# A change to a kernel

A Trainium2 kernel in Tile. Each change is traced through the code before it is run; then its result is given, and at the end why.

## The inputs

From the reference program:

~~~python
D_MODEL = 1024
BATCH = 1
SEQ = 512
DEPTH = 1
SSM_HEADS = 16
SSM_HEAD_DIM = 64
SSM_WIDTH = SSM_HEADS * SSM_HEAD_DIM
SSM_GROUPS = 2
SSM_STATE = 128
SSM_CONV = 4
SSM_CHUNK = 256
SSM_CONV_WIDTH = SSM_WIDTH + 2 * SSM_GROUPS * SSM_STATE
MLA_HEADS = 8
MLA_Q_RANK = 384
MLA_KV_RANK = 256
MLA_NOPE_DIM = 128
MLA_ROPE_DIM = 64
MLA_V_DIM = 128
MLA_WIDTH = MLA_HEADS * MLA_V_DIM
MIX_WIDTH = SSM_WIDTH + MLA_WIDTH
ATTN_BLOCK = 128
ROPE_THETA = 10000.0
IN_SPLITS = (SSM_WIDTH, SSM_CONV_WIDTH, SSM_HEADS, MLA_Q_RANK, MLA_KV_RANK, MLA_ROPE_DIM)
IN_WIDTH = sum(IN_SPLITS)
PEER_HEADS = 8
PEER_N_KEYS = 128
PEER_N_EXPERTS = PEER_N_KEYS ** 2
PEER_HALF_DIM = 128
PEER_TOPK = 16
PEER_TOKEN_BLOCK = 128
DEEPNORM_ALPHA = (2.0 * DEPTH) ** 0.25
DEEPNORM_BETA = (8.0 * DEPTH) ** -0.25
NORM_EPS = 1e-5
kernel_name = 'hybrid_ssd_mla_peer_block'
~~~

The reference program's inputs, by name, type and shape:

~~~text
x: float32 [1, 512, 1024]
ln_in_g: float32 [1024]
ln_in_b: float32 [1024]
w_in: float32 [1, 1024, 3280]
conv_w: float32 [1, 4, 1536]
conv_b: float32 [1, 1536]
dt_bias: float32 [1, 16]
a_log: float32 [1, 16]
d_skip: float32 [1, 16]
ssm_norm_g: float32 [1, 1024]
q_norm_g: float32 [1, 384]
w_q_b: float32 [1, 384, 1536]
kv_norm_g: float32 [1, 256]
w_kv_b: float32 [1, 256, 2048]
w_out: float32 [1, 2048, 1024]
ln_mix_g: float32 [1, 1024]
ln_mix_b: float32 [1, 1024]
w_query: float32 [1, 1024, 2048]
sub_keys: float32 [1, 8, 2, 128, 128]
u_table: float32 [1, 16384, 1024]
v_table: float32 [1, 16384, 1024]
ln_ffn_g: float32 [1, 1024]
ln_ffn_b: float32 [1, 1024]
~~~

## The kernel

This version passes the check below. Parts that the changes do not touch are left out, as marked.

~~~python
import math
from contextlib import ExitStack
import ml_dtypes
import numpy as np
import concourse.bass as bass
import concourse.tile as tile
from concourse import mybir
from concourse._compat import with_exitstack
F32 = mybir.dt.float32
F32R = mybir.dt.float32r
F16 = mybir.dt.float16
BF16 = mybir.dt.bfloat16
I32 = mybir.dt.int32
U32 = mybir.dt.uint32
AF = mybir.ActivationFunctionType
OP = mybir.AluOpType
AX = mybir.AxisListType
PSUM = bass.MemoryType.PSUM
DRAM = bass.MemoryType.DRAM
S = 512
D = 1024
NB = 4
EPS = 1e-5
ALPHA = 2.0 ** 0.25
NEG = -1.0e30
SCALE = 192.0 ** -0.5
NT = 384
UA = 64
UB = 16
UG = UA + UB
NX = NT - UG
NU = 320
ND = NU // 32
PIECES = 3
FIRST = 44
KEEP = 47
MORE = 12
REST = 8
LEAD = KEEP + MORE + REST
PRE = 88
AHEAD = 76
GAP = max(0, PRE - LEAD - 1)
UROWS = 6
RES = 3
LASTC = 120
T_U = 3.45
T_Q = 6.3
ROWS = 5
GP = 4
ENDU = 9
WV = 0.86
BESIDE = 32
BSTEP = 25
GST = (1, 3, 5, 7)
LOWA = (*range(2, 32, 2), 34)
SCB = 6
GSC = 2.0 ** 14
BIG = 1.5 * 2.0 ** 26
GG = 48 - UG // 8
C_COS, C_SIN, C_PQ, C_END = 0, 512, 1024, 1152
T_TRI, T_DK, T_RK, T_END = 0, 128, 256, 384
P_CW, P_CB, P_LG, P_LB, P_QG, P_KG, P_SG, P_END = 0, 48, 60, 68, 76, 79, 81, 89
@with_exitstack
def tile_block(ctx: ExitStack, tc: tile.TileContext, I, out):
    nc = tc.nc
    ctx.enter_context(tc.manual_schedule())
    V, A, T, G = nc.vector, nc.scalar, nc.tensor, nc.gpsimd
    opened = []
    def pool(name, bufs=1, **kw):
        p = tc.alloc_tile_pool(name=name, bufs=bufs, **kw)
        opened.append(p)
        return p
    def close(*ps):
        for p in ps:
            opened.remove(p)
            p.release()
    def mm3(ps, lh, ll, rh, rl, start, stop):
        T.matmul(ps, lh, rh, start=start, stop=False)
        T.matmul(ps, lh, rl, start=False, stop=False)
        T.matmul(ps, ll, rh, start=False, stop=stop)
    def chain(*gs):
        for g in gs:
            yield from g
    class Stream:
        def __init__(self, p, name, srcs, shape, raw=2, la=1, lo=None, bufs=None):
            self.bufs = bufs or la + 1
            self.held, self.hold, self.place, self.xr = (), None, {}, None
            self.lo = lo or (lambda n: V)
            self.p, self.name, self.srcs, self.shape, self.rawb, self.la = p, name, srcs, shape, raw, la
            self.raw, self.hi, self.w, self.nl, self.nh, self.ns, self.ha = {}, {}, {}, 0, 0, 0, 0
        def loads(self, m):
            while self.nl < min(m, len(self.srcs)):
                if self.rawb == 4 and self.nl % 4 == 3:
                    t = self.xr.tile(self.shape, F32, name=self.name + "rx", bufs=1)
                else:
                    t = self.p.tile(self.shape, F32, name=self.name + "r", bufs=3)
                t = t[:, :self.srcs[self.nl].shape[-1]]
                nc.sync.dma_start(t, self.srcs[self.nl])
                self.raw[self.nl] = t
                self.nl += 1
        def tiles(self, n, k):
            if n in self.place:
                return self.place[n][k]
            if k == 0 and self.ha and n % 4 == 3:
                return self.xp.tile(self.shape, F32R, name=self.name + "hx", bufs=1)
            p, x, nb = (self.hold, str(n), 1) if n in self.held else (self.p, "", self.bufs)
            return p.tile(self.shape, F32R, name=self.name + "hl"[k] + x, bufs=nb)
        def his(self, m):
            while self.nh < min(m, len(self.srcs)):
                n = self.nh
                self.loads(n + 1)
                r = self.raw[n]
                h = self.tiles(n, 0)[:, :r.shape[-1]]
                A.activation(h, r, AF.Copy)
                self.hi[n] = h
                self.nh += 1
        def splits(self, m):
            while self.ns < min(m, len(self.srcs)):
                n = self.ns
                self.his(n + 1 + self.ha)
                r, h = self.raw.pop(n), self.hi.pop(n)
                l = self.tiles(n, 1)[:, :r.shape[-1]]
                if beside[0]:
# ... lines 124 to 128 left out
                self.ns += 1
                if self.xr and n % 4 == 3:
                    self.rawb = 4
                self.loads(n + 1 + self.rawb)
        def get(self, n):
            self.w.pop(n - 1, None)
            self.splits(n + 1 + self.la)
            return self.w[n]
    def rsqrt(p, v, shape, tag):
        a = p.tile(shape, F32, name=tag + "a", bufs=2)
        b = p.tile(shape, F32, name=tag + "b", bufs=2)
        y = p.tile(shape, F32, name=tag + "y", bufs=2)
        V.tensor_scalar(a.bitcast(U32), v.bitcast(U32), 1, None, op0=OP.logical_shift_right)
        V.tensor_scalar(y.bitcast(U32), a.bitcast(U32), -1.0, float(0x5F3759DF), op0=OP.mult, op1=OP.add)
        for _ in range(3):
            V.scalar_tensor_tensor(a, y, -0.5, y, op0=OP.mult, op1=OP.mult)
            V.tensor_tensor(b, a, v, op=OP.mult)
            V.scalar_tensor_tensor(y, b, 1.5, y, op0=OP.add, op1=OP.mult)
        return y
    def sqrt_rs(p, v, shape, tag, eps):
        h, q, y, a = (p.tile(shape, F32, name=tag + n) for n in "hqya")
        A.activation(q, v, AF.Sqrt, bias=eps)
        V.tensor_scalar(h, v, EPS, -0.5, op0=OP.add, op1=OP.mult)
        V.reciprocal(y, q)
        V.tensor_tensor(a, y, y, op=OP.mult)
        V.tensor_tensor(a, a, h, op=OP.mult)
        V.scalar_tensor_tensor(y, a, 1.5, y, op0=OP.add, op1=OP.mult)
        return y
    def sqrt_chain(p, mv, tag, out, eps):
        h, q, a, y = (p.tile([128, 1], F32, name=tag + n) for n in "hqay")
        A.activation(q, mv[:, 1:2], AF.Sqrt, bias=eps)
        V.tensor_scalar(h, mv[:, 1:2], EPS, -0.5, op0=OP.add, op1=OP.mult)
        yield
        V.reciprocal(y, q)
        yield
        V.scalar_tensor_tensor(a, y, h, y, op0=OP.mult, op1=OP.mult)
        yield
        V.scalar_tensor_tensor(y, a, 1.5, y, op0=OP.add, op1=OP.mult)
        out.append(y)
        yield
    def norm_chain(p, mv, tag, out):
        v = [p.tile([128, 1], F32, name=tag + n, bufs=2) for n in "vhay"]
# ... lines 171 to 177 left out
        for _ in range(3):
# ... lines 179 to 181 left out
            V.scalar_tensor_tensor(y, a, 1.5, y, op0=OP.add, op1=OP.mult)
        out.append(y)
        yield
    def bn(p, t, tag):
        st = p.tile([128, 2, 6], F32, name=tag + "st", bufs=2)
        mv = p.tile([128, 2], F32, name=tag + "mv", bufs=2)
        for i in range(2):
            V.bn_stats(st[:, i], t[:, i * 512:(i + 1) * 512])
            yield
        V.bn_aggr(mv, st.rearrange("p a b -> p (a b)"))
        yield mv
    def norm_stats(p, t, tag):
        for mv in bn(p, t, tag):
            pass
        o = []
        for _ in norm_chain(p, mv, tag, o):
            pass
        return mv, o[0]
    cs2 = pool("cs2", side="right")
    C = cs2.tile([128, C_END], F32, name="C")
    PAR = cs2.tile([128, P_END], F32, name="PAR")
    HR = cs2.tile([128, 48], F32, name="HR")
    ident = cs2.tile([128, 128], F32, name="ident")
    cosT = C[:, C_COS:C_COS + 512]
    sinT = C[:, C_SIN:C_SIN + 512]
    nub = cs2.tile([128, 512], BF16, name="nub")
    def rows(t, i):
        nc.sync.dma_start(t, bass.AP(tensor=I["rows"].tensor, offset=I["rows"].offset + i * D,
                                       ap=[[0, 128], [D, 2], [1, D]]))
    def row1(t, i):
        G.dma_start(t, bass.AP(tensor=I["rows"].tensor, offset=I["rows"].offset + i * D, ap=[[0, 128], [1, D]]))
    dram = pool("dram", space=DRAM)
    xsp = dram.tile([NB, 128, D], F32, name="xsp")
    gsp = dram.tile([NT // 32, 128, 128, 32], F32, name="gsp")
    acd = dram.tile([64, 128], F32, name="acd")
    ixd = dram.tile([UB, 128], I32, name="ixd")
    hbd = dram.tile([128, UB], F32, name="hbd")
    asp = dram.tile([PRE - KEEP, 128, NU], F32, name="asp")
    wst = pool("wst")
    zx = pool("zx")
    zt = zx.tile([128, NB, D], F32, name="zt")
    xs = [zx.tile([128, NB, 512], F32, name=f"xs{e}") for e in range(2)]
    hp = pool("hp")
    HH = hp.tile([128, 8, S], F32R, name="HH")
    HL = hp.tile([128, 8, S], F32R, name="HL")
    wk = pool("wk")
    CT = wk.tile([128, T_END], F32, name="CT")
    tri = CT[:, T_TRI:T_TRI + 128]
    ntm = wk.tile([128, 128], BF16, name="ntm")
    ones = wk.tile([128, 128], F32, name="ones")
    xres = pool("xres")
    XH = xres.tile([128, NB, D], F32, name="XH")
    psA = pool("psA", bufs=4, space=PSUM)
    psB = pool("psB", bufs=4, space=PSUM)
    pa = lambda: psA.tile([128, 512], F32, name="pa")
    pb = lambda: psB.tile([128, 512], F32, name="pb")
# ... lines 238 to 257 left out
    def item():
        cnt[0] += 1
        return win.get(cnt[0] - 1)
    for b in range(NB):
        nc.sync.dma_start(XH[:, b], I["x"][b * 128:(b + 1) * 128, :])
    nc.sync.dma_start(ident, I["idn"])
    nc.sync.dma_start(PAR, I["fpar"])
    win.loads(2)
    nc.sync.dma_start(CT, I["cst1"])
    nc.sync.dma_start(C, I["cst"])
    nc.sync.dma_start(HR, bass.AP(tensor=I["hrow"].tensor, offset=I["hrow"].offset, ap=[[0, 128], [1, 48]]))
    win.loads(3)
    nc.sync.dma_start(ntm, I["cb"][:, 0:128])
    nc.sync.dma_start(nub, I["cb"][:, 512:1024])
    V.memset(ones, 1.0)
    eps = lnp.tile([128, 1], F32, name="eps")
    V.memset(eps, EPS)
    mv4 = lnp.tile([128, NB, 2], F32, name="mv4")
    w0 = lnp.tile([128, 1], F32, name="w0")
# ... lines 277 to 280 left out
    for p in range(2):
        bs = slice(2 * p, 2 * p + 2)
        for b in (2 * p, 2 * p + 1):
            st6 = lnp.tile([128, 2, 6], F32, name="st6", bufs=2)
# ... lines 285 to 287 left out
        nm = lnp.tile([128, 2], F32, name="nm", bufs=2)
# ... lines 289 to 304 left out
    for k in range(8):
        ht = lnp.tile([128, S], F32, name="ht", bufs=3)
        pl, pg = PAR[:, P_LB + k:P_LB + k + 1], PAR[:, P_LG + k:P_LG + k + 1]
        A.activation(ht, PS8[k], AF.Identity, bias=pl, scale=pg)
# ... lines 309 to 317 left out
    def proj_k(ps, hl, k):
        h, l = (z.rearrange("p (k c) -> p k c", k=8)[:, k] for z in hl)
        mm3(ps, h, l, HH[:, k], HL[:, k], k == 0, k == 7)
# ... lines 321 to 336 left out
    btok = ssd.tile([128, NB, 2, 128], F32, name="btok")
    bcT = ssd.tile([128, 4, S], F32, name="bcT")
    qlh = lat.tile([128, 3, S], F32R, name="qlh")
    qll = lat.tile([128, 3, S], F32R, name="qll")
    kvh = lat.tile([128, 2, S], F32R, name="kvh")
    kvl = lat.tile([128, 2, S], F32R, name="kvl")
    kpe = [lat.tile([128, S], F32R, name=f"kpe{i}") for i in range(2)]
    kd = wk.tile([128, S], F32, name="kd")
    def proj(i):
        if i < 2:
            return two[i]
        hl = item()
        ps = pa()
        for k in range(8):
            proj_k(ps, hl, k)
        return ps
    cu, co = {}, {}
    def conv_a(i, ps):
        c = i - 1
        u = wk.tile([128, S + 3], F32, name="cu", bufs=2)
        a = wk.tile([128, S], F32, name="ca", bufs=3)
        V.memset(u[:, 0:3], 0.0)
        A.activation(u[:, 3:], ps, AF.Copy)
        w = lambda t: PAR[:, P_CW + c * 4 + t:P_CW + c * 4 + t + 1]
        V.tensor_scalar(a, u[:, 0:S], w(0), PAR[:, P_CB + c:P_CB + c + 1], op0=OP.mult, op1=OP.add)
        for t in range(1, 4):
            V.scalar_tensor_tensor(a, u[:, t:t + S], w(t), a, op0=OP.mult, op1=OP.add)
        cu[i] = a
    def conv_b(i):
        a = cu.pop(i)
        if i <= 4:
            o = bcT[:, i - 1]
        else:
            o = wk.tile([128, S], F32, name="co", bufs=2)
        A.activation(o, a, AF.Silu)
        co[i] = o
    def conv_c(i):
        o = co.pop(i)
        if i in (3, 4):
            return
        ps = pb()
        for c in range(NB):
            T.transpose(ps[:, c * 128:(c + 1) * 128], o[:, c * 128:(c + 1) * 128], ident)
        pv = ps.rearrange("p (c t) -> p c t", c=NB)
        if i <= 2:
            A.activation(btok[:, :, i - 1, :], pv, AF.Copy)
        else:
            A.activation(xs[(i - 5) // 4][:, :, (i - 5) % 4 * 128:((i - 5) % 4 + 1) * 128], pv, AF.Copy)
    de_ = {}
    def decay_rows(n):
        if n < 8:
            t = de_[n] = ssw.tile([128, 8, 128], F32, name="de", bufs=4)
            G.dma_start(t.rearrange("p h l -> p (h l)"),
                        acd[n * 8:(n + 1) * 8].rearrange("h l -> (h l)")[None, :].to_broadcast([128, 1024]))
    dtt = ssw.tile([128, NB, 16], F32, name="dtt")
    nac = ssw.tile([128, NB, 16], F32, name="nac")
    eac = ssw.tile([128, NB, 16], F32, name="eac")
    dec_s = ssw.tile([128, NB, 16], F32, name="decs")
    cdec = ssw.tile([128, NB, 16], F32, name="cdec")
    aa = ssw.tile([128, NB, 16], F32, name="aa")
    ssq = lat.tile([128, NB, 2], F32, name="ssq")
    def dt_prep():
# ... lines 399 to 401 left out
        t = [ssw.tile([128, NB, 16], F32, name=f"dp{i}") for i in range(5)]
        nA = ssw.tile([128, 16], F32, name="nA")
# ... lines 404 to 428 left out
        acT = wk.tile([128, S + 3], F32, name="cu", bufs=2)[0:64, 0:128]
# ... lines 430 to 440 left out
        A.activation(f(eac), f(nac), AF.Exp, scale=-1.0)
# ... lines 442 to 446 left out
    def ssd_cb(c):
        sl = slice(c * 128, (c + 1) * 128)
        pc = pb()
        for e in range(2):
            T.matmul(pc[:, e * 128:(e + 1) * 128], bcT[:, e, sl], bcT[:, 2 + e, sl], start=True, stop=True)
        cbT = SD["cb"] = ssw.tile([128, 2, 128], F32, name="cbT")
        A.activation(cbT.rearrange("p a b -> p (a b)"), pc[:, :256], AF.Copy)
    def ssd_a(c, g):
        de = de_[c * 2 + g]
        for h in range(8):
            hh = g * 8 + h
            A.activation(de[:, h], de[:, h], AF.Exp, bias=nac[:, c, hh:hh + 1])
        V.tensor_tensor(de, de, SD["cb"][:, g:g + 1].to_broadcast([128, 8, 128]), op=OP.mult)
    def ssd_m(c, g):
        de = de_[c * 2 + g]
        V.tensor_tensor(de, de, ntm[:, None, :].to_broadcast([128, 8, 128]), op=OP.add)
    def ssd_x(c):
        xdt = SD["xdt"] = ssw.tile([128, D], F32, name="xdt")
        sh = [128, 8, 64]
        for g in range(2):
            hs = slice(g * 8, g * 8 + 8)
            V.tensor_tensor(hb(xdt)[:, hs], hb(xs[g][:, c]), dtt[:, c, hs, None].to_broadcast(sh), op=OP.mult)
        if c < NB - 1:
            xdw = SD["xdw"] = ssw.tile([128, D], F32, name="xdw")
            V.tensor_tensor(hb(xdw), hb(xdt), dec_s[:, c, :, None].to_broadcast([128, 16, 64]), op=OP.mult)
        for g in range(2):
            V.tensor_tensor(hb(xs[g][:, c]), hb(xs[g][:, c]),
                            HR[:, 32 + g * 8:40 + g * 8, None].to_broadcast(sh), op=OP.mult)
    def ssd_off(c):
        if c:
            for g in range(2):
                po = pb()
                T.matmul(po, bcT[:, 2 + g, c * 128:(c + 1) * 128], prev[0][:, g * 512:(g + 1) * 512],
                         start=True, stop=True)
                yo = wk.tile([128, S + 3], F32, name="cu", bufs=2)[:, :512]
                V.tensor_tensor(hb(yo), hb(po), eac[:, c, g * 8:(g + 1) * 8, None].to_broadcast([128, 8, 64]), op=OP.mult)
                V.tensor_tensor(xs[g][:, c], xs[g][:, c], yo, op=OP.add)
# ... lines 484 to 496 left out
    def ssd_s(c):
        nxt = ssw.tile([128, D], F32, name="prev", bufs=2)
        if c:
            V.tensor_tensor(hb(nxt), hb(prev[0]), cdec[:, c, :, None].to_broadcast([128, 16, 64]), op=OP.mult)
        for g in range(2):
            pS = pb()
            T.matmul(pS, btok[:, c, g], SD["xdw"][:, g * 512:(g + 1) * 512], start=True, stop=True)
            if c:
                V.tensor_tensor(nxt[:, g * 512:(g + 1) * 512], nxt[:, g * 512:(g + 1) * 512], pS, op=OP.add)
            else:
                A.activation(nxt[:, g * 512:(g + 1) * 512], pS, AF.Copy)
        prev[0] = nxt
    def gate_mul(c, e, eng):
        eng.tensor_tensor(xs[e][:, c], xs[e][:, c], zt[:, c, e * 512:(e + 1) * 512], op=OP.mult)
    def gate(c, e):
        if e == 0:
            gate_mul(c, e, V)
        t = wk.tile([128, S], F32, name="co", bufs=2) if e == 0 else ml.tile([128, S], F32, name="rp")
        A.activation(t, xs[e][:, c], AF.Square, accum_out=ssq[:, c, e:e + 1])
    def gate2():
        v = lat.tile([128, NB], F32, name="gv")
        V.tensor_tensor(v, ssq[:, :, 0], ssq[:, :, 1], op=OP.add)
        V.tensor_scalar(v, v, 1.0 / 1024, EPS, op0=OP.mult, op1=OP.add)
        a, b, rs = (lat.tile([128, NB], F32, name="rq" + i) for i in "aby")
# ... lines 521 to 532 left out
    def y_tr(k):
        e, ks = k // 4, slice(k % 4 * 128, (k % 4 + 1) * 128)
        ps = psT.tile([128, 512], F32, name="pt")
        for c in range(NB):
            T.transpose(ps[:, c * 128:(c + 1) * 128], xs[e][:, c, ks], ident)
        if k == 4:
            XL[1] = zx.tile([128, NB, 512], F32R, name="xs0")
        g = PAR[:, P_SG + k:P_SG + k + 1]
        pv = ps.rearrange("p (c t) -> p c t", c=NB)
        h = ZH[:, :, k * 128:(k + 1) * 128]
        A.activation(h, pv, AF.Copy, scale=g)
        V.scalar_tensor_tensor(XL[e][:, :, ks], pv, g, h, op0=OP.mult, op1=OP.subtract)
    def rope(pool_, px, prot, tag, bufs):
        a = pool_.tile([128, S], F32, name=tag, bufs=bufs)
        V.tensor_tensor(a, px, cosT, op=OP.mult)
        V.tensor_tensor(prot, prot, sinT, op=OP.mult)
        V.tensor_tensor(a, a, prot, op=OP.add)
        return a
    def k_rope():
        p1, p2 = pb(), pb()
        T.matmul(p1, CT[0:64, T_DK:T_DK + 128], kd[0:64], start=True, stop=True)
        T.matmul(p2, CT[0:64, T_RK:T_RK + 128], kd[0:64], start=True, stop=True)
        kr = rope(wk, p1, p2, "co", 2)
        A.activation(kpe[0], kr, AF.Copy)
        V.tensor_tensor(kpe[1], kr, kpe[0], op=OP.subtract)
# ... lines 558 to 591 left out
    def do(n):
        for f, *a in work[n]:
            f(*a)
    qraw = {}
    sqs, lrs = {}, {}
    def lat_a(i):
        m = 3 if i == 15 else 2
        ps = pb()
        for b in range(NB):
            T.matmul(ps[:, b:b + 1], sqs[i][:, b * 128:(b + 1) * 128], ones[:, 0:1], start=True, stop=True)
        v = lat.tile([128, NB], F32, name="lv", bufs=2)
        V.tensor_scalar(v, ps[:, 0:NB], 1.0 / (128 * m), EPS, op0=OP.mult, op1=OP.add)
        rs = rsqrt(lat, v, [128, NB], "ls")
        dg = wk.tile([128, S], F32, name="co", bufs=2)
        for b in range(NB):
            V.tensor_scalar(dg[:, b * 128:(b + 1) * 128], ident, rs[:, b:b + 1], None, op0=OP.mult)
        lrs[i] = dg
    def lat_b(i):
        ps = pb()
        T.matmul(ps, ones, lrs[i], start=True, stop=True)
        lo, hi, g0, oh, ol = (0, 3, P_QG, qlh, qll) if i == 15 else (3, 5, P_KG, kvh, kvl)
        for m in range(lo, hi):
            V.scalar_tensor_tensor(qraw[m], qraw[m], PAR[:, g0 + m - lo:g0 + m - lo + 1], ps,
                                   op0=OP.mult, op1=OP.mult)
            A.activation(oh[:, m - lo], qraw[m], AF.Copy)
            V.tensor_tensor(ol[:, m - lo], qraw[m], oh[:, m - lo], op=OP.subtract)
    for i in range(13, 18):
# ... lines 619 to 621 left out
        q = qraw[i - 13] = wk.tile([128, S], F32, name="qr", bufs=5)
        A.activation(q, ps, AF.Copy)
        sqs[i] = wk.tile([128, S], F32, name="ca", bufs=3)
# ... lines 625 to 656 left out
    XL = [mix.tile([128, NB, 512], F32R, name="xl"), None]
    MH = mix.tile([128, 8, S], F32R, name="MH")
    ML = mix.tile([128, 8, S], F32R, name="ML")
    def mixk(k, b):
        if k < 8:
            return ZH[:, b, k * 128:(k + 1) * 128], XL[k // 4][:, b, k % 4 * 128:(k % 4 + 1) * 128]
        return MH[:, k - 8, b * 128:(b + 1) * 128], ML[:, k - 8, b * 128:(b + 1) * 128]
# ... lines 664 to 666 left out
    pu = lambda: psU.tile([128, 512], F32, name="pu")
    ml = pool("ml", side="right")
    pp = pu
    pt3 = [ml.tile([128, 256], F32R, name=f"pt3{j}") for j in range(2)]
# ... lines 671 to 673 left out
    def evac(ps, h, l):
        A.activation(h, ps, AF.Copy)
        V.tensor_tensor(l, ps, h, op=OP.subtract)
    def pair(nm, w=S, bufs=2):
        return (ml.tile([128, w], F32R, name=nm + "h", bufs=bufs), ml.tile([128, w], F32R, name=nm + "l", bufs=bufs))
    def q_pe(p):
# ... lines 680 to 684 left out
        qx = ml.tile([128, S], F32, name="qx")
# ... lines 686 to 694 left out
        q2 = [ml.tile([128, S], F32R, name=f"q2{e}", bufs=2) for e in range(2)]
        qp = [ml.tile([128, S], F32R, name="qp" + n) for n in "hl"]
# ... lines 697 to 702 left out
    def v_proj(p):
        wh, wl = item()
        vh = ml.tile([128, NB, 256], F32R, name="vh", bufs=2)
        vl = ml.tile([128, NB, 256], F32R, name="vl", bufs=2)
# ... lines 707 to 720 left out
    pt = lambda: psT.tile([128, 512], F32, name="pt")
# ... lines 722 to 728 left out
        A.activation(QN[h][0], ps, AF.Copy, scale=SCALE)
# ... lines 730 to 739 left out
    def scores(h, qb):
        n = max(256, 128 * (qb + 1))
        qs = slice(qb * 128, (qb + 1) * 128)
        ps = psT.tile([128, 512], F32, name="pt")
# ... lines 744 to 748 left out
        mx = ml.tile([128, 1], F32, name="mx", bufs=4)
        P = ml.tile([128, n], F32, name=f"P{qb}", bufs=2)
        V.tensor_tensor_reduce(P, ps[:, :n], nub[:, 512 - n:], -1.0, 3.0e38, OP.add, OP.min, mx)
        PT[h, qb] = (P, mx)
    def p_exp(h, qb):
        P, mx = PT[h, qb]
        sm = ml.tile([128, 1], F32, name="sm", bufs=4)
        A.activation(P, P, AF.Exp, bias=mx, scale=-1.0, accum_out=sm)
        PT[h, qb] = (P, sm)
    def p_scale(h, qb):
        P, sm = PT[h, qb]
        n = 128 * (qb + 1)
        V.reciprocal(sm, sm)
        if qb > 1 and h < 7:
            A.activation(P[:, :n], P[:, :n], AF.Copy, scale=sm)
        else:
            V.tensor_scalar(P[:, :n], P[:, :n], sm, None, op0=OP.mult)
        PT[h, qb] = P
    TT = {}
    def p_tr(h, kb):
        ps = psT.tile([128, 512], F32, name="pt")
# ... lines 770 to 780 left out
    def p_v(h, kb):
        vh, vl = vv[h // 2]
        hs = slice((h % 2) * 128, (h % 2) * 128 + 128)
        if kb == 0:
            MO[h] = psO.tile([128, 512], F32, name="po")
        th, tl, q0 = TT.pop((h, kb))
        mm3(MO[h][:, q0:], vh[:, kb, hs], vl[:, kb, hs], th, tl, kb == 0, kb == 3)
        if kb == 3:
            evac(MO.pop(h), MH[:, h], ML[:, h])
    def w_out_mm(acc, b, k, hl):
        for e in range(2):
            cs = slice(e * 512, (e + 1) * 512)
            mm3(acc[b, e], *mixk(k, b), hl[0][:, cs], hl[1][:, cs], k == 0, k == 15)
    def w_out_step(acc, bl, k):
        hl = item()
        for b in bl:
            w_out_mm(acc, b, k, hl)
# ... lines 798 to 809 left out
    for st in range(39):
# ... lines 811 to 845 left out
        if st == GST[3] + 8:
            ZH = zx.tile([128, NB, D], F32R, name="zt")
# ... lines 848 to 857 left out
    px = lambda: psX.tile([128, 512], F32, name="px")
    pw = lambda: psW.tile([128, 512], F32, name="pw")
    xt = pool("xt", side="right")
    XT = xt.tile([128, 16, S], F32R, name="XT")
    XTH, XTL = XT[:, :8], XT[:, 8:]
    spare = lambda c0: XT[:, :, c0:c0 + 64].bitcast(F32)
    wide = lambda z: z.rearrange("p (a b) -> p a b", b=64)
    scl = xt.tile([128, 1], F32, name="scl")
    one = xt.tile([128, NU - NX], F32, name="one")
    V.memset(one, 1.0)
    ix3 = xt.tile([128, 128], I32, name="ix3")
    g3 = xt.tile([128, 128], F32, name="g3")
    G0 = xt.tile([128, NT // 32 - ND, 8, 32], F32, name="G0")
    lnq = pool("lnq", side="right")
    ROW = lnq.tile([128, 2, D], F32, name="ROW")
    ident = lnq.tile([128, 128], F32, name="ident")
# ... lines 874 to 876 left out
    def load_h(b):
        hres[b] = lnq.tile([128, D], F32, name="hres", bufs=3)
        nc.sync.dma_start(hres[b], xsp[b])
    def ln_mix(b, acc):
        t = lnq.tile([128, D], F32, name="xm", bufs=3)
        for e in range(2):
            cs = slice(e * 512, (e + 1) * 512)
            V.scalar_tensor_tensor(t[:, cs], hres[b][:, cs], ALPHA, acc[b, e], op0=OP.mult, op1=OP.add)
        mv, rs = norm_stats(lnq, t, "lm")
        V.scalar_tensor_tensor(t, t, mv[:, 0:1], ROW[:, 0], op0=OP.subtract, op1=OP.mult)
        V.scalar_tensor_tensor(t, t, rs, ROW[:, 1], op0=OP.mult, op1=OP.add)
        nc.sync.dma_start(xsp[b], t)
        return t
    def xt_block(b, t):
        bs = slice(b * 128, (b + 1) * 128)
        for e in range(2):
            ps = px()
            for k in range(4):
                T.transpose(ps[:, k * 128:(k + 1) * 128], t[:, (e * 4 + k) * 128:(e * 4 + k + 1) * 128], ident)
            pv_ = ps.rearrange("p (k c) -> p k c", k=4)
            oh, ol = XTH[:, e * 4:e * 4 + 4, bs], XTL[:, e * 4:e * 4 + 4, bs]
            A.activation(oh, pv_, AF.Copy)
            V.tensor_tensor(ol, pv_, oh, op=OP.subtract)
    sc, qT = {}, {}
    def w_query_fm(m):
# ... lines 902 to 911 left out
        if m < 16:
            qT[m] = rq.tile([128, S], F32, name="qT", bufs=2)
            A.activation(qT[m], ps, AF.Copy)
    def sub_scores(m):
        q = qT.pop(m)
        if m % 4 == 0 and m:
            load_sk(m // 4 + 1)
        ps = px()
        for b in range(NB):
            bs = slice(b * 128, (b + 1) * 128)
            T.matmul(ps[:, bs], q[:, bs], SK[m // 4][:, m % 4], start=True, stop=True)
        sc[m] = rq.tile([128, NB, 128], F32, name="sc", bufs=SCB)
        A.activation(sc[m].rearrange("p a b -> p (a b)"), ps, AF.Copy)
    def top16(src, w, val, idx):
# ... lines 926 to 930 left out
        for b in range(NB):
            t2.append(rt.tile([128, 128], F32, name="t2", bufs=4)[:, :w])
# ... lines 933 to 938 left out
    IJG = {}
    late_c = []
    def stage1(m):
        yield top16(sc.pop(m), 128, TV4[:, :, m], TI4[:, :, m])
        h = m // 2
        if m % 2:
            cand = rt.tile([128, NB, 88], F32, name="cand")
            for c0, a0, na, w in ((0, 0, 1, 16), (16, 1, 3, 8), (40, 4, 12, 4)):
                sh = [128, NB, na, w]
                (V if m == 15 else G).tensor_tensor(
                    cand[:, :, c0:c0 + na * w].rearrange("p h (a b) -> p h a b", a=na),
                    TV4[:, :, m - 1, a0:a0 + na, None].to_broadcast(sh),
                    TV4[:, :, m, None, 0:w].to_broadcast(sh), op=OP.add)
            late_c.append((cand, h))
        if late_c and (m % 2 == 0 or m == 15):
            cand, h = late_c.pop()
            yield (0.7 if m == 15 else 0.0) + top16(cand, 88, TS4[:, :, h], PO4[:, :, h])
    def decode(p, TS, PO, TI, ia, blocks, nb):
        f4 = lambda z: z.rearrange("p b h k -> p (b h k)")
        g4 = lambda z: z.rearrange("p b h k -> p (b h) k")
        d = p.tile([128, nb, 8, 16], F32, name="dd")
        V.tensor_tensor(g4(d), g4(TS), g4(TS)[:, :, 0:1].to_broadcast([128, nb * 8, 16]), op=OP.subtract)
        sm_ = lambda n, dt=F32: p.tile([128, nb * 128], dt, name=n)
        p3, p2, pf, b1 = sm_("p3", U32), sm_("p2", U32), sm_("pf"), sm_("b1")
        a1, af, sm = p3.bitcast(F32), p2.bitcast(F32), b1[:, :nb * 8]
        abf = p.tile([128, nb, 2, 128], F16, name="abf")
        ti = p.tile([128, 2, 8, 16, 2], F16, name="tif", bufs=2)
        pos = f4(PO)
        ab = lambda e: abf[:, :, e]
        v4 = lambda z: z.rearrange("p (b k) -> p b k", b=nb)
        V.tensor_scalar(p3, pos, 3, None, op0=OP.logical_shift_right)
        V.tensor_scalar(p2, pos, 2, None, op0=OP.logical_shift_right)
# ... lines 971 to 977 left out
        V.tensor_copy(ab(0), v4(af))
        V.tensor_tensor(a1, a1, b1, op=OP.min)
        V.tensor_scalar(b1, af, 0.0, 8.0, op0=OP.is_equal, op1=OP.mult)
        V.tensor_tensor(pf, pf, a1, op=OP.subtract)
# ... lines 982 to 986 left out
        for b in range(nb):
            o = IJG[blocks[b]] = ijp.tile([128, 3, 8, 16], F32, name="ijg", bufs=3) if b < 3 else p.tile([128, 3, 8, 16], F32, name="ijg3")
# ... lines 989 to 991 left out
        for b in (2, 0, 1, 3):
# ... lines 993 to 995 left out
            eq = p.tile([128, 16, 16, 16], F16, name="eq")
# ... lines 997 to 1002 left out
            if b != 3:
                ti = p.tile([128, 2, 8, 16, 2], F16, name="tif", bufs=2)
# ... lines 1005 to 1014 left out
            if b == 3:
                ijg = IJG.pop(3)
                f = lambda z: z.rearrange("p h k -> p (h k)")
                V.scalar_tensor_tensor(ix3, f(ijg[:, 0]), 128.0, f(ijg[:, 1]), op0=OP.mult, op1=OP.add)
                V.tensor_copy(g3, f(ijg[:, 2]))
                yield 0.5
    def stage2():
        yield from decode(rt2, TS4, PO4, TI4, iaE, (0, 1, 2, 3), 4)
    GT, UR = {}, {}
    done = []
    def ug_index(tmp):
        ijg = IJG[2]
# ... lines 1027 to 1037 left out
    def ug_fetch(n):
        if n < UG:
            UR[n] = ug.tile([128, D], F32, name="urow", bufs=UROWS)
            ap = UR["ix"][:, n:n + 1] if n < UA else UR["ixb"][:, n - UA:n - UA + 1]
            G.indirect_dma_start(out=UR[n], out_offset=None, in_=I["u"],
                                 in_offset=bass.IndirectOffsetOnAxis(ap=ap, axis=0))
    def ug_dots():
# ... lines 1045 to 1047 left out
        for n in range(UG):
            r = UR.pop(n)
            V.scalar_tensor_tensor(r, r, 1.0, UR["xp"], op0=OP.mult, op1=OP.mult,
                                   accum_out=hd[:, n:n + 1] if n < UA else hb[:, n - UA:n - UA + 1])
# ... lines 1052 to 1098 left out
    def g_head(b):
        ijg = IJG.pop(b)
        ps = pw()
        for x, e in enumerate((1, 2, 0)):
            T.transpose(ps[:, x * 128:(x + 1) * 128], ijg[:, e].rearrange("p h k -> p (h k)"), ident)
        jT = ijp.tile([128, 64, 2], F16, name="jT", bufs=2)
        gT = ijp.tile([128, 64, 2, 2], F16, name="gT")
        rT = ijp.tile([128, 8, 4, 2], F32, name="rT", bufs=2)
# ... lines 1107 to 1111 left out
    def digits():
        dT = ijp.tile([128, 2, 64, 2], F16, name="dT")
        i = GT["ps"][0][:, 2]
        x = B1.rearrange("p a b c -> p (a b c)").bitcast(F32)[:, :128].rearrange("p (k c) -> p k c", c=2)
        V.tensor_scalar(x, i, -3.5, BIG, op0=OP.add, op1=OP.add)
        V.tensor_scalar(dT[:, 0], x, -BIG, None, op0=OP.add)
        V.tensor_tensor(dT[:, 1], i, dT[:, 0], op=OP.subtract)
        GT["d"] = dT
    def g_low():
        pr, b = GT.pop("ps")
        _, gT, rT = GT[b]
        x = B1.rearrange("p a b c -> p (a b c)").bitcast(F32)[:, :64].rearrange("p (n k c) -> p n k c", n=8, c=2)
        V.scalar_tensor_tensor(gT[:, :, 1], pr[:, 1], GSC, gT[:, :, 0], op0=OP.mult, op1=OP.subtract)
        even = lambda e: gT[:, :, e].rearrange("p (n r k) c -> p n r k c", n=8, r=2)[:, :, 0]
        V.tensor_scalar(x, even(0), 1.0e-9, None, op0=OP.max)
        V.reciprocal(x, x)
        V.tensor_tensor(rT, x, even(1), op=OP.mult)
    def build_g():
        AT = gb.tile([128, 32, 16, 2], F16, name="tens")
        BT = gb.tile([128, 32, 16, 2], F16, name="units")
        def half(n):
            k0 = n % 16 * 4
            for z, it, w, e in ((AT, iotaE[:, 0:128:8], 16, 0), (B1, iotaE[:, 0:8], 8, 1)):
                b = [128, 32, w, 2]
                V.tensor_tensor(z, it[:, None].to_broadcast(b),
                                GT["d"][:, e, k0:k0 + 32, None].to_broadcast(b), op=OP.is_equal)
        def gates(n, m):
            k = slice(n % 8 * 4, n % 8 * 4 + (m - n) * 4)
            b = [128, (m - n) * 4, 2, 8, 2]
            gT = GT[n // 16][1][:, n % 16 * 4:n % 16 * 4 + (m - n) * 4]
            V.tensor_tensor(BT[:, k].rearrange("p k (e i) c -> p k e i c", e=2), B1[:, k, None].to_broadcast(b),
                            gT[:, :, :, None].to_broadcast(b), op=OP.mult)
        def hot(n):
            jT, _, rT = GT[n // 16]
            m = n % 16
            oj = gb.tile([128, 4, 128, 2], F16, name="oj", bufs=2)
# ... lines 1148 to 1150 left out
            g = ga.tile([128, 4, 16, 16, 2], F16, name="g", bufs=2)
# ... lines 1152 to 1169 left out
        for n in range(48):
            if n == BSTEP:
                next(dots)
            least[0] = 2 if n > 37 and n % 3 != 1 else 1
            b, g = divmod(n, 16)
            oj, og = nxt
            lump = 0.0
            if n < 47:
                m = n + 1
                if m % 8 == 0 or m == GG:
                    gates(m, GG if m // 8 == GG // 8 and m < GG else m // 8 * 8 + 8)
                    lump += 0.7
                nxt = hot(m)
                if m % 8 == 7 and m < 47:
                    half(m + 1)
                    lump += 1.15
            if g % 4 == 0:
                stg = gs[(n // 4 + 1) % 2].tile([128, 128, 32], F32, name="stg")
# ... lines 1188 to 1197 left out
            if g % 4 == 3:
                k = n // 4
                if k < ND:
                    done.append(min(FIRST, un[0] // 4 * 4))
                    late.append((n + 2, k, stg))
                    e = [done[k] + (128 - done[k]) * x // PIECES for x in range(PIECES + 1)]
                    stores.extend((gsp[k][:, x:y], stg[:, x:y]) for x, y in zip(e, e[1:]))
                else:
                    A.activation(G0[:, k - ND], stg[:, 0:8], AF.Copy)
                    e = [8 + 120 * x // PIECES for x in range(PIECES + 1)]
                    stores.extend((gsp[k][:, x:y], stg[:, x:y]) for x, y in zip(e, e[1:]))
            while stores:
                nc.scalar.dma_start(*stores.pop(0))
                if n < 47:
                    break
            if late and late[0][0] <= n:
                _, k, z = late.pop(0)
                acts = ALL[0][:, :done[k], k * 32:k * 32 + 32]
                V.tensor_tensor(acts, acts, z[:, :done[k]], op=OP.mult)
                lump += 0.15 + done[k] * 0.034
            if b < 2:
                if g == 9:
# ... lines 1220 to 1236 left out
    def pump(g, us):
        bal[0] = min(bal[0] + us, us)
        while bal[0] > 0:
            c = next(g, None)
            if c is None:
                bal[0] = 0.0
                return False
            bal[0] -= c
        return True
    acc = {(b, e): px() if b == 0 else pw() for b in range(3) for e in range(2)}
    for k in range(10):
        w_out_step(acc, (0, 1, 2), k)
        if k == 1:
            V.memset(scl, 1.0)
            rows(ROW, 2)
            nc.sync.dma_start(ident, I["idn"])
            for b in range(3):
                load_h(b)
# ... lines 1255 to 1257 left out
    for b in range(NB):
        for k in range(10, 16):
            w_out_mm(acc3 if b == 3 else acc, b, k, held[k])
            if k == 13 and b >= 2:
                xt_block(b - 2, xm[b - 2])
            if k == 14 and b == 3:
                xt_block(2, xm[2])
        if b < 3:
# ... lines 1266 to 1278 left out
    ALL = [aps[0].tile([128, FIRST, NU], F32, name="acts")]
    out_ = pool("aout")
    an = [0]
    ACT = {}
    sizes = (KEEP, MORE, REST)
    away = []
    prepared = [0]
    def act_tile():
        n, k = an[0] % LEAD, 0
        while n >= sum(sizes[:k + 1]):
            k += 1
        if k >= len(aps) or an[0] >= LEAD + prepared[0]:
            return None
        an[0] += 1
        if n < FIRST:
            return ALL[0][:, n]
        return aps[k].tile([128, NU], F32, name="act", bufs=sizes[k] - (0 if k else FIRST))
    def end_tile():
        while an[0] % LEAD < FIRST:
            an[0] += 1
        return act_tile().bitcast(F32R)
    def more_act(p):
        aps.append(p)
        refill()
    def refill():
        while away:
            t = act_tile()
            if t is None:
                return
            c = away.pop(0)
            G.dma_start(t, asp[c - KEEP])
            ACT[c] = t
    UO = {}
    def u_half(c, e, psum=None):
# ... lines 1313 to 1317 left out
        if e:
            del UO[c]
            t = None if away else act_tile()
            if t is not None:
                ACT[c] = t
                A.activation(t[:, :NX], ps, AF.Gelu)
                A.activation(t[:, NX:], one, AF.Copy)
            else:
                t = out_.tile([128, NU], F32, name="aout", bufs=3)
                A.activation(t[:, :NX], ps, AF.Gelu)
                A.activation(t[:, NX:], one, AF.Copy)
                nc.sync.dma_start(asp[c - KEEP], t)
                away.append(c)
    def u_chunk(c, psum=None):
        for e in range(2):
            u_half(c, e, psum)
# ... lines 1334 to 1342 left out
    ident = ijp.tile([128, 128], F32, name="ident")
    nc.sync.dma_start(ident, I["idn"])
    iotaE = ijp.tile([128, 128, 2], F16, name="iotaE")
    nc.sync.dma_start(iotaE.rearrange("p a b -> p (a b)"), I["ch"][:, 0:256])
    rt = pool("rt", side="right")
    TS4 = rt.tile([128, NB, 8, 16], F32, name="ts")
    PO4 = rt.tile([128, NB, 8, 16], U32, name="po")
    TV4 = rt.tile([128, NB, 16, 16], F32, name="tv")
    TI4 = rt.tile([128, NB, 16, 16], U32, name="ti")
    rq = pool("rq")
    SK = {}
    def load_sk(q):
        if q < 4:
            SK[q] = rq.tile([128, 4, 128], F32, name="SK", bufs=2)
            nc.sync.dma_start(SK[q].rearrange("p a b -> p (a b)"), I["skT"][:, q * 512:(q + 1) * 512])
    load_sk(0)
    load_sk(1)
    tm = [0.0, 0.0]
    least = [0]
    def step_u():
        e = len(UO)
        u_half(un[0], e)
        un[0] += e
        tm[0] += T_U / 2
        if not e and lo_on[0] is V and not beside[0]:
            tm[1] += 1.2
    un = [uc]
    def drive(fill):
        n = 0
        while True:
            if (tm[0] <= tm[1] and len(aps) == 1 or n < least[0]) and un[0] < (PRE - RES if len(aps) > 1 else AHEAD):
                step_u()
                n += 1
                continue
            c = next(fill, None)
            if c is None:
                return
            tm[1] += c
            n = 0
    fill = iter(())
    for m in range(17):
# ... lines 1384 to 1389 left out
        if m:
            fill = chain(fill, stage1(m - 1))
            tm[1] = max(tm[1], tm[0] - 3.0)
        while tm[1] < tm[0] + T_Q:
            c = next(fill, None)
            if c is None:
# ... lines 1396 to 1405 left out
    UR["ix"] = ijp.tile([128, UA], I32, name="uix")
    UR["ixb"] = ijp.tile([128, UB], I32, name="uixb")
    UR["hd"] = ijp.tile([128, UA], F32, name="uhd")
    UR["hdb"] = ijp.tile([128, UB], F32, name="uhdb")
    UR["g"] = ijp.tile([UG, 128], F32, name="ugw")
    rt2 = pool("rt2")
    iaE = rt2.tile([128, 16, 16], F16, name="iaE")
    nc.sync.dma_start(iaE.rearrange("p a b -> p (a b)"), I["ch"][:, 256:512])
    lo_on[0] = V
    close(psX)
    psG = pool("psG", space=PSUM)
    UR["xp"] = psG.tile([128, D], F32, name="xp")
# ... lines 1418 to 1421 left out
    gb.tile([128, 24], F32, name="edge")
# ... lines 1423 to 1425 left out
    UR["w"] = gb.tile([UG, 128], F32, name="uw")
    UR["m"] = gb.tile([UG, 2], F32, name="um")
    B1 = gb.tile([128, 32, 8, 2], F16, name="unit")
# ... lines 1429 to 1431 left out
    GS = [-1, 0, 0]
    def gather():
# ... lines 1434 to 1438 left out
        row = lambda s: (gp2 if s % ROWS < 3 else gp4).tile([128, D], F32, name="row", bufs=3 if s % ROWS < 3 else ROWS - 3)
        hd = gp3.tile([128, 128], F32, name="hd")
        ac = gp2.tile([128, D], F32, name="ac")
        V.tensor_scalar(wide(ac), x3, ALPHA, None, op0=OP.mult)
        R = {}
        yield 0.1
        def fetch(s):
            if s < 256:
                R[s] = row(s)
                G.indirect_dma_start(out=R[s], out_offset=None, in_=I["u"] if s < 128 else I["v"],
                                     in_offset=bass.IndirectOffsetOnAxis(ap=ix3[:, s % 128:s % 128 + 1], axis=0))
# ... lines 1450 to 1455 left out
        for s in range(256):
# ... lines 1457 to 1459 left out
            fetch(s + ROWS - 1)
            r = R.pop(s)
            if s < 128:
                V.scalar_tensor_tensor(wide(r), wide(r), 1.0, x3, op0=OP.mult, op1=OP.mult, accum_out=hd[:, s:s + 1])
# ... lines 1464 to 1481 left out
        close(gp4, gp2, gp3)
    vst = pool("vst")
    aps.append(pool("act3"))
    win.xr = pool("wsr")
    fill = gather()
    next(fill)
    gt = {}
    open_ = lambda c: sum(d <= c for d in done)
    def load_g(q):
        if 2 <= q < 32 and q not in gt:
            gt[q] = vst.tile([128, NT // 32, 4, 32], F32, name="gt", bufs=2)
            nb = open_(q * 4)
            part = lambda b0, b1: more_g.append((q, b0, b1))
            if nb < ND:
                part(ND, NT // 32)
            if nb:
                part(0, nb if nb < ND else NT // 32)
    more_g = []
    def step_g():
        if more_g:
            q, b0, b1 = more_g.pop(0)
            m = min(b1, b0 + GP)
            nc.sync.dma_start(gt[q][:, b0:m], gsp[b0:m, :, q * 4:q * 4 + 4, :].rearrange("b j i t -> j b i t"))
            if m < b1:
                more_g.insert(0, (q, m, b1))
            elif more_g and m - b0 + more_g[0][2] - more_g[0][1] <= GP:
                step_g()
    for q in range(2):
        load_g(q)
    while more_g:
        step_g()
# ... lines 1513 to 1520 left out
    va = [[psV.tile([128, 512], F32, name=f"va{b}{e}") for e in range(2)] for b in range(3)]
    PP = {}
    pend, last = [], {}
    def v_prep(c):
        load_g(c // 4)
        if c % 4 == 0:
            load_g(c // 4 + 1)
        step_g()
        a = ACT.pop(c)
        P = vst.tile([128, NT], F32, name="P", bufs=2)
        nb = open_(c)
        if nb:
            V.tensor_tensor(P[:, :nb * 32].rearrange("p (b t) -> p b t", t=32), a[:, :nb * 32].rearrange("p (b t) -> p b t", t=32),
                            gt[c // 4][:, :nb, c % 4, :], op=OP.mult)
        if nb < ND:
            A.activation(P[:, nb * 32:NU], a[:, nb * 32:], AF.Copy)
        A.activation(P[:, NU:].rearrange("p (b t) -> p b t", t=32), G0[:, :, c] if c < 8 else gt[c // 4][:, ND:, c % 4, :], AF.Copy)
        if c > 8 and c % 4 == 3:
            gt.pop(c // 4)
        prepared[0] += 1
        return P
    def v_sb(c, nm):
        if c > LASTC:
            t = end_tile()
            if nm == "Ph":
                x = end_tile()
                last[c] = x[:, 128:256]
                return ((t[:, :256], 0, 256), (x[:, :128], 256, NT))
            return ((t[:, :256], 0, 256), (last.pop(c), 256, NT))
        return ((vst.tile([128, NT], F32R, name=nm, bufs=3), 0, NT),)
    def v_hi(c, P):
        Ph = v_sb(c, "Ph")
        for t, a, b in Ph:
            A.activation(t, P[:, a:b], AF.Copy)
        pend.append((c, P, Ph))
    def v_lo():
        if pend:
            c, P, Ph = pend.pop()
            Pl = v_sb(c, "Pl")
            for (t, a, b), (h, _, _) in zip(Pl, Ph):
                V.tensor_tensor(t, P[:, a:b], h, op=OP.subtract)
            blk = lambda z: [t[:, i:i + 128] for t, a, b in z for i in range(0, b - a, 128)]
            PP[c] = (blk(Ph), blk(Pl))
    def v_mm(b, c, hl, es=(0, 1)):
        Ph, Pl = PP[c]
        h, l = hl
        for e in es:
            cs = slice(e * 512, (e + 1) * 512)
            T.matmul(va[b][e], Ph[b], h[:, cs], start=c == 0, stop=False)
            T.matmul(va[b][e], Ph[b], l[:, cs], start=False, stop=False)
        for e in es:
            cs = slice(e * 512, (e + 1) * 512)
            T.matmul(va[b][e], Pl[b], h[:, cs], start=False, stop=c == 127)
    def v_chunk(c):
        v_lo()
        P = v_prep(c + 2)
        if uc == 128:
            v_hi(c + 2, P)
        hl = item()
        if uc < 128:
            v_hi(c + 2, P)
        for b in range(3):
            v_mm(b, c, hl)
    vc = 0
    uc = un[0]
    for c in range(2):
        while uc < PRE - 1 + c:
            u_chunk(uc)
            uc += 1
            if uc > un[0] + 2:
                pump(fill, 2.3)
        v_hi(c, v_prep(c))
# ... lines 1593 to 1596 left out
    def dots_to():
        if not GS[1]:
            GS[1:] = units() - ENDU, GS[0]
        want = 253 - max(0.0, (256 - GS[2]) * (units() - ENDU) / GS[1])
        more = True
        while more and GS[0] < want:
            more = pump(fill, 0.1)
        return more
    while vc <= LASTC:
        w = 1.0
        if uc == 128 and not win.place:
            i0 = len(items) - 127 + LASTC
            xv = [XT[:, 2 * j:2 * j + 2].rearrange("p a b -> p (a b)") for j in range(8)]
            win.place = {i0 + j: (xv[2 * j], xv[2 * j + 1]) for j in range(4)}
        refill()
        if uc < 128 and vc >= GAP:
            u_chunk(uc)
            uc += 1
            w = 2.0
            if GS[0] >= 0 and more:
                more = dots_to()
        v_chunk(vc)
# ... lines 1619 to 1621 left out
        else:
            more = more and dots_to()
            if more and units() < ENDU:
                more = pump(fill, 2.6)
            if not more and fin is None:
                fin = pool("fin", side="right")
                R2 = fin.tile([128, 2, D], F32, name="R2")
                for i in range(2):
                    row1(R2[:, i], 4 + i)
                xr = [fin.tile([128, D], F32, name=f"xr{b}") for b in range(3)]
                for b in range(3):
                    G.dma_start(xr[b], xsp[b])
    held = {}
    for c in range(LASTC + 1, 128):
        v_lo()
        if c + 2 < 128:
# ... lines 1638 to 1640 left out
    def ln_out(b):
        t = xr[b]
        st = fin.tile([128, 2, 6], F32, name="fst", bufs=2)
        mv = fin.tile([128, 2], F32, name="fmv", bufs=2)
# ... lines 1645 to 1657 left out
        for i, _ in enumerate(ch):
            yield
            if b == 2 and i in (0, 1):
                cs = ce[i]
                V.scalar_tensor_tensor(t[:, cs], t[:, cs], mv[:, 0:1], R2[:, 0, cs], op0=OP.subtract, op1=OP.mult)
                yield
        rs = o[0]
        for e in range(2):
# ... lines 1666 to 1670 left out
            V.scalar_tensor_tensor(t[:, cs], t[:, cs], rs, R2[:, 1, cs], op0=OP.mult, op1=OP.add)
            (nc.scalar if b == 2 and e else nc.sync).dma_start(out[b * 128:(b + 1) * 128, cs], t[:, cs])
    A.activation(xr[2], xr[2], AF.Copy, scale=ALPHA)
    w0 = fin.tile([128, 1], F32, name="w0")
    epf = fin.tile([128, 1], F32, name="epf")
    V.memset(epf, EPS)
    A.activation(w0, xr[2][:, 0:1], AF.Square)
    A.activation(w0, w0, AF.Sqrt, bias=epf)
# ... lines 1679 to 1690 left out
def _host(inp):
# ... lines 1692 to 1717 left out
    cb[:, 0:512] = np.tile(np.where(le, 0, NEG), 4)
# ... lines 1719 to 1731 left out
    c[:, C_COS:C_COS + 512] = np.tile(np.cos(ang).T.astype(f), (4, 1))
    c[:, C_SIN:C_SIN + 512] = np.tile(np.concatenate([-np.sin(ang).T, np.sin(ang).T]).astype(f), (2, 1))
# ... lines 1734 to 1737 left out
    for p in range(4):
# ... lines 1739 to 1742 left out
        vvv = wkv[:, :, p, :, 128:].reshape(2, 128, 256).transpose(1, 0, 2).reshape(128, 512)
        parts.append(np.concatenate([t[:, 2], vvv, t[:, 0], kk[:, 0], t[:, 1], kk[:, 1]], 1))
    o["wqkv"] = np.stack(parts)
    o["wo"] = a["w_out"][0].reshape(16, 128, 1024)
# ... lines 1747 to 1754 left out
def kernel(**inputs):
    import concourse.bacc as bacc
    from concourse.bass_utils import run_bass_kernel_spmd
    arrays = _host(inputs)
    nc = bacc.Bacc("TRN2", target_bir_lowering=False, num_devices=1, dynamic_dma_scratch_size=4096)
    ins = {k: nc.dram_tensor(k, v.shape, mybir.dt.from_np(v.dtype), kind="ExternalInput").ap() for k, v in arrays.items()}
    out = nc.dram_tensor("out_0_dram", (S, D), F32, kind="ExternalOutput").ap()
    with tile.TileContext(nc) as tc:
        tile_block(tc, ins, out)
    r = run_bass_kernel_spmd(nc, [arrays], core_ids=[0])
    return r.results[0]["out_0_dram"].reshape(1, S, D)
~~~

## The check

Each version is built for the chip and then run in the instruction-level simulator with its race detector on. The run must end, and the outputs must be finite and agree with the reference within bounds. A version can fail by a data race, a semaphore race, a deadlock, NaN or inf, wrong values, a read of memory that it has not written, or a refusal by the build. The simulator fills memory that was never written with NaN and refuses most reads of bytes that still belong to an earlier tile. Tile gives a tile its slot at its first write; tiles of one tag take their slots in the order in which the code first writes them, while other ready work may be reordered; a deadlock over slots is found when the kernel is built.

## Change 1, to the kernel above

~~~diff
--- before.py
+++ after.py
@@ -35,7 +35,7 @@
 FIRST = 44
 KEEP = 47
 MORE = 12
-REST = 8
+REST = 1
 LEAD = KEEP + MORE + REST
 PRE = 88
 AHEAD = 76
@@ -46,7 +46,8 @@
 T_U = 3.45
 T_Q = 6.3
 ROWS = 5
-GP = 4
+GP = 2
+GC = 8
 ENDU = 9
 WV = 0.86
 BESIDE = 32
@@ -1488,9 +1489,9 @@
     gt = {}
     open_ = lambda c: sum(d <= c for d in done)
     def load_g(q):
-        if 2 <= q < 32 and q not in gt:
-            gt[q] = vst.tile([128, NT // 32, 4, 32], F32, name="gt", bufs=2)
-            nb = open_(q * 4)
+        if 0 < q < 128 // GC and q not in gt:
+            gt[q] = vst.tile([128, NT // 32, GC, 32], F32, name="gt", bufs=2)
+            nb = open_(q * GC + GC - 1)
             part = lambda b0, b1: more_g.append((q, b0, b1))
             if nb < ND:
                 part(ND, NT // 32)
@@ -1501,15 +1502,11 @@
         if more_g:
             q, b0, b1 = more_g.pop(0)
             m = min(b1, b0 + GP)
-            nc.sync.dma_start(gt[q][:, b0:m], gsp[b0:m, :, q * 4:q * 4 + 4, :].rearrange("b j i t -> j b i t"))
+            nc.sync.dma_start(gt[q][:, b0:m], gsp[b0:m, :, q * GC:q * GC + GC, :].rearrange("b j i t -> j b i t"))
             if m < b1:
                 more_g.insert(0, (q, m, b1))
             elif more_g and m - b0 + more_g[0][2] - more_g[0][1] <= GP:
                 step_g()
-    for q in range(2):
-        load_g(q)
-    while more_g:
-        step_g()
     next(fill)
     next(fill)
     refill()
@@ -1522,25 +1519,24 @@
     PP = {}
     pend, last = [], {}
     def v_prep(c):
-        load_g(c // 4)
-        if c % 4 == 0:
-            load_g(c // 4 + 1)
+        if c % GC == 0:
+            load_g(c // GC + 1)
         step_g()
         a = ACT.pop(c)
         P = vst.tile([128, NT], F32, name="P", bufs=2)
         nb = open_(c)
         if nb:
             V.tensor_tensor(P[:, :nb * 32].rearrange("p (b t) -> p b t", t=32), a[:, :nb * 32].rearrange("p (b t) -> p b t", t=32),
-                            gt[c // 4][:, :nb, c % 4, :], op=OP.mult)
+                            gt[c // GC][:, :nb, c % GC, :], op=OP.mult)
         if nb < ND:
             A.activation(P[:, nb * 32:NU], a[:, nb * 32:], AF.Copy)
-        A.activation(P[:, NU:].rearrange("p (b t) -> p b t", t=32), G0[:, :, c] if c < 8 else gt[c // 4][:, ND:, c % 4, :], AF.Copy)
-        if c > 8 and c % 4 == 3:
-            gt.pop(c // 4)
+        A.activation(P[:, NU:].rearrange("p (b t) -> p b t", t=32), G0[:, :, c] if c < GC else gt[c // GC][:, ND:, c % GC, :], AF.Copy)
+        if c > GC and c % GC == GC - 1:
+            gt.pop(c // GC)
         prepared[0] += 1
         return P
     def v_sb(c, nm):
-        if c > LASTC:
+        if c > LASTC + 3:
             t = end_tile()
             if nm == "Ph":
                 x = end_tile()
~~~

### Trace

1. Diff, in order.
 - `REST = 1`: `LEAD` goes from 67 to 60 and `GAP` from 20 to 27. The `act3` share shrinks from 8 tiles to 1.
 - `GP = 2`, `GC = 8`: blocks per `gt` DMA, and chunks per `gt` group.
 - `load_g`: `gt` becomes [128, 12, 8, 32] F32 with two buffers; the open count is taken at the last chunk of the group.
 - `step_g`: the DRAM slice is `q*GC:q*GC+GC`.
 - The initial load loop goes.
 - `v_prep`: group indices use `GC`; `G0` serves `c < GC`; the pop is at `c % 8 == 7`.
 - `v_sb`: end tiles are used only for `c > LASTC + 3`, that is 124 to 127.

2. Removed prefetch. The old `load_g` required `2 <= q`, so `for q in range(2): load_g(q)` queued nothing and `while more_g` ran zero times. No wait or data goes with it.

3. Space. `gt` was 12·4·32·4 = 6144 B, two slots 12288 B. It is now 12288 B, two slots 24576 B, so +12288 B. `act3` loses 7·320·4 = 8960 B. Net +3328 B per partition while `vst` and `act3` are open together. The total cannot be formed, since pools such as `wst`, `gp2` and `gp4` are partly in unprinted lines. This stays a small open risk.

4. Act ring with `LEAD` = 60. Is `asp[c - KEEP]`, which has 41 rows, ever indexed beyond chunk 87? Before the main loop `uc` reaches 88 and `prepared` is 2. At iteration `vc`, `prepared` = vc+2, so `an` may reach 62+vc. At vc = 26, `refill` can bring `an` to 88 and `away` empties. At vc = 27 = `GAP`, `an` = 88 < 89 and chunk 88 gets a tile. At vc = 28, 89 < 90. The last, chunk 127, comes at vc = 66: 127 < 128. No store goes past row 40.

5. Slot reuse. Chunk 119 has n = 59, the only slot of `act3`, last held by chunk 59. It needs `119 < 60 + prepared`, so `v_prep(59)` has already been issued. Chunks 60 to 103 reuse `ALL[0][:, 0:44]` under the same guard. No slot cycle forms.

6. End tiles. After 128 tiles, `an % 60` = 8, so `end_tile` skips to 164 (n = 44). Chunks 124 to 127 need 4·3 = 12 tiles: 164 to 175, three in pool 0 and nine in pool 1. The guard is 164 < 60 + 125. Slots 44 to 55 last held chunks 104 to 115, all popped by then. For 124 and up, `last[c]` is set by "Ph" and popped by "Pl" under the same condition.

7. Chunks 121, 122 and 123 now stay in `vst` with `bufs=3`. Should all three stay live to the end, is there a fourth claimant? 121 is written from `v_chunk(119)`, 122 from `v_chunk(120)`, and 123 in the tail loop, taking the slot of 120, whose matmuls belong to `v_chunk(120)`. No later `vst` tile of tag "Ph" or "Pl" exists, because 124 uses `end_tile`. Three slots hold three chunks; this closes by count.

8. Timing of `gt`. `v_prep(8q)` calls `load_g(q+1)`, then `step_g` runs in each of the eight preps 8q to 8q+7. The longest list is 0 to 12 in twos, 6 steps; with nb = 9 it is 1 + 5 = 6. Group q+1 is therefore complete before c = 8q+8. First trip: c = 0 loads group 1. Last: `load_g(16)` is rejected by `q < 128 // GC`. Group q−1 was last read at 8q−1, so two slots suffice.

9. Group 0 is never loaded. `gt[0]` would be needed if `open_(c)` were nonzero for c < 8. The old code also had no groups for c < 8, and `done` comes from `min(FIRST, un[0] // 4 * 4)` with `un` started from `uc`, which is not fully printed. The requirement on `done` is the same: every value at least 8. `G0` has eight columns and serves c = 0 to 7 exactly.

10. Which DRAM bytes does a group read? The writer for k < ND is `e = [done[k] + (128 - done[k]) * x // PIECES ...]` followed by `gsp[k][:, x:y]`. Columns below `done[k]` of block k are never stored. `done[k]` is a multiple of 4, at most 44.

11. Old reader: groups of 4 with `open_(q*4)`. A block counted there has d <= 4q, so every column read was at or above `done[k]`. Example: d = 44 entered at q = 11, columns 44 to 47.

12. New reader: `nb = open_(q * GC + GC - 1)`. For q = 5, this is `open_(47)`, and it counts blocks with d = 44. `step_g` then reads `gsp[b0:m, :, 40:48, :]` for them, but columns 40 to 43 were never written. `FIRST` = 44 is 4 modulo 8, so this occurs for any block whose `done` reached the cap. `un[0]` is driven towards `AHEAD` = 76 and then `PRE - RES` = 85 around `build_g`, so at least the later blocks have 44. An earlier block with done 12, 20, 28 or 36 does the same in its own group.

13. Are the copied bytes used? For c = 40 to 43, `nb = open_(c)` excludes blocks with d = 44; the multiply stops at `:nb*32` and the rest is copied from `a`. For c = 44 to 47 the columns are written. So nothing unwritten enters `P`, and the values would be right. The DMA itself nevertheless reads never-written DRAM and moves the NaN fill into `gt`.

14. DMA form: with i and t contiguous, each run is 8·32·4 = 1024 B, outer dim 128 partitions, and both APs stay within their tensors. `gsp` and `gt` are both F32, so no cast arises on the sync queue.

15. `GAP` also shifts the order of weight items. The item list lies in unprinted lines; the verdict does not rest on it.

16. Weighing. The ring, end tiles and `gt` rotation close by count. The one concrete defect is step 12: a DMA over columns 40 to 43 of blocks whose store begins at 44, met on every schedule around `v_prep(32)` to `v_prep(39)`. Because no compute consumes those bytes, it passes only if a DMA may carry unwritten DRAM unnoticed. The check names reads of unwritten memory as failures, so the forecast is that read, with the 3328 B growth as a lesser risk.

Verdict before the run: it reads memory that it has not written, or goes out of bounds (chance of passing: 36 in 100).

### Result

The version produced NaN or inf.

~~~text
NonfiniteError: gsp_68 has 16384 nan elements, 25%
~~~

## Trying a fix

Step 12 found this. The refused read of `gsp_68` covers 2·128·8·32 = 65536 elements; its 16384 NaN, 25%, are 128·4·32, four unstored columns of one block. `open_(q * GC + GC - 1)` admits a `done` inside the group, so `done` must be a multiple of `GC`.

~~~diff
--- before.py
+++ after.py
@@ -1200,5 +1200,5 @@
                 k = n // 4
                 if k < ND:
-                    done.append(min(FIRST, un[0] // 4 * 4))
+                    done.append(min(FIRST, un[0]) // GC * GC)
                     late.append((n + 2, k, stg))
                     e = [done[k] + (128 - done[k]) * x // PIECES for x in range(PIECES + 1)]
~~~

With every `done` a multiple of 8, capped at 40, a block open at a group's last chunk is open at its first. Stores start there too, so columns 40 to 43 reach DRAM and are multiplied through `gt`. No tile grows. A `done` of 12 would become 8, still served by `G0` below chunk 8. The shorter act ring or the end tiles may still hide a second fault, but their counts close. Chance of passing: 82 in 100.

The patched version passed the check.

The run confirms that aligning `done` to `GC` ends the NaN read; the patched version was not run on a chip. The patch cures the fault: stores now begin on group edges. It gives up the early multiply of up to four columns per block, which go through DRAM instead. The cause's "must be a multiple of `GC`" is too strong, since another way of splitting the loads would also avoid the read. The remark that a `done` of 8 is "still served by `G0` below chunk 8" is wrong for these blocks: `G0` holds only blocks `ND` and up, while the columns below `done[k]` of block k are multiplied in place through `acts`, which is why `done` may not fall below 8.

## Why change 1 failed

The deciding rule is the check's fill of unwritten memory with NaN: a DMA may copy only columns that an earlier store wrote. Before the change the multiple of 4 in `done` matched the four-column groups, so an open block was stored from a group edge.

By the code the stray columns never enter `P`, because `v_prep` multiplies only `:nb` with `nb = open_(c)`. A chip would copy stale bytes and ignore them (not run).

The trace in hindsight. The forecast was right about the kind of access, though it expected a report of an unwritten read and the checker reported NaN. Steps 12 and 13 decided it and hold. The share of NaN adds a limit to step 12's example: a DMA whose two blocks both have 44 would show 50% in group 5, so the reported one pairs an affected block with a clean one, in group 5 or an earlier group. Step 12's values of `done` and step 15 rested on left-out lines. The result settles step 16's doubt whether a DMA may carry unwritten DRAM unnoticed: it may not here. The patched version keeps the 3328 B growth of step 3 and passes, so that doubt closes.

To carry over. When a change widens the group a DMA reads, check that no read covers columns before the start of a partial store; starting every partial store at a multiple of the new group is one way (here, an admission test on the group's first column alone would leave columns that `open_(c)` admits unloaded in `gt`); consumers that skip the extra columns do not stop this checker.
